# A change to a kernel

A Trainium2 kernel in raw Bass. Each change is traced through the code before it is run; then its result is given, and at the end why.

## The inputs

From the reference program:

~~~python
D_MODEL = 1024
BATCH = 1
SEQ = 256
DEPTH = 1
HEAD_DIM = 64
N_HEADS_A = D_MODEL // (2 * HEAD_DIM)
N_HEADS_B = D_MODEL // (2 * HEAD_DIM)
WIDTH_A = N_HEADS_A * HEAD_DIM
WIDTH_B = N_HEADS_B * HEAD_DIM
MIX_WIDTH = WIDTH_A + WIDTH_B
N_IDX_HEADS = 8
IDX_DIM = 64
TOPK_MAX = 256
D_FF = 2816
N_BUCKETS = 32
MAX_DISTANCE = 128
SPARSE_BLOCK = 32
SB_BLOCK = 128
N_SUBLAYERS = 3
N_MOD = 3 * N_SUBLAYERS
EPS = 1e-6
IN_SIZES = [WIDTH_A, WIDTH_A, WIDTH_A, N_IDX_HEADS * IDX_DIM, IDX_DIM, N_IDX_HEADS,
            WIDTH_B, WIDTH_B, WIDTH_B]
IN_COLS = sum(IN_SIZES)
IN_SPLITS = list(np.cumsum(IN_SIZES)[:-1])
DEPTH_2 = 2
N_A = DEPTH_2 // 2
N_B = DEPTH_2 - N_A
DIFF_HEADS = 8
DIFF_HEAD_DIM = 64
DIFF_V_DIM = 2 * DIFF_HEAD_DIM
DIFF_QK_WIDTH = DIFF_HEADS * 2 * DIFF_HEAD_DIM
DIFF_V_WIDTH = DIFF_HEADS * DIFF_V_DIM
MLA_HEADS = 8
MLA_NOPE = 128
MLA_ROPE = 64
MLA_V = 128
Q_LORA = 384
KV_LORA = 256
D_FF_2 = 4 * D_MODEL
ROPE_THETA = 10000.0
SUBLN_EPS = 1e-5
def setup_inputs(seed=0):
    out = dict(first_inputs(seed))
    for name, value in second_inputs(seed + 1).items():
        if name != "x":
            out[name + "_2"] = value
    return out
def setup_inputs(seed=0):
    import zlib
    import numpy as np
    out = dict(_drawn_inputs(seed))
    spreads = {}
    factors = {'g_out_b': 3.159,
     'attn_norm_g_2': 3.169,
     'lambda_q2_2': 8.0,
     'lambda_k2_2': 6.884,
     'subln_g_2': 4.569,
     'kv_in_norm_g_2': 8.0,
     'kv_norm_g_2': 8.0,
     'q_norm_g_2': 8.0,
     'mlp_norm_g_2': 2.743,
     'final_norm_g_2': 7.879,
     'lambda_q1_2': 6.194,
     'lambda_k1_2': 3.055}
    for name, (base, spread) in spreads.items():
        noise = np.random.default_rng([zlib.crc32(name.encode()), seed]).standard_normal(out[name].shape)
        drawn = base * np.exp(spread * noise) if base else spread * noise
        out[name] = __import__('jax').numpy.asarray(drawn.astype(out[name].dtype))
    for name, factor in factors.items():
        out[name] = (out[name] * factor).astype(out[name].dtype)
    return out
~~~

## The kernel

This version passes the check below. Parts that the changes do not touch are left out, as marked.

~~~python
from collections import Counter, namedtuple
from contextlib import ExitStack
import numpy as np
import concourse.bass as bass
from concourse import mybir
P = 128
D = 1024
T = 256
UW = 1024
CW = 2 * UW
NR = 5
NS = 5
# ... lines 13 to 26 left out
COLS = {}
# ... lines 28 to 30 left out
    COLS[_name] = _at
# ... lines 32 to 41 left out
LAST = 3
# ... lines 43 to 45 left out
        for _ in range(2):
# ... lines 47 to 89 left out
        self.at, self.free = at, []
class Places:
    def __init__(self, items):
        self.items, self.leaving = list(items), []
    def take(self):
        return self.items.pop(0)
    def give(self, place, *free):
        place.free = list(free)
# ... lines 98 to 107 left out
class Side:
    def __init__(self, width, gap=2, cost=0):
        self.width, self.gap, self.cost, self.now = width, gap, cost, 0
        self.waiting, self.active = [], []
    def add(self, part, when=lambda: True):
        self.waiting.append((part, when))
# ... lines 114 to 121 left out
    def begin(self):
        for n, (part, when) in enumerate(self.waiting):
# ... lines 124 to 130 left out
        for _ in range(2):
# ... lines 132 to 135 left out
    def step(self, begin=True):
# ... lines 137 to 139 left out
        at, part = self.active.pop(0)
# ... lines 141 to 146 left out
def schedule():
# ... lines 148 to 151 left out
    def add(kind, **fields):
        key = (kind, *fields)
        if key not in SHAPES:
            SHAPES[key] = namedtuple("Step", ("kind", *fields))
        steps.append(SHAPES[key](kind, *fields.values()))
    def tick(name, n=1):
        counts[name] += n
        return name, counts[name]
# ... lines 160 to 163 left out
    def latest(*tokens):
        best = {}
        for name, value in tokens:
            best[name] = max(value, best.get(name, 0))
        return list(best.items())
    banks = Places([Place(b) for b in range(4, 8)])
    fix = [Place(b) for b in range(4)]
    def open_fix():
        banks.items[:] = banks.items + fix
    def close_fix():
        for b in fix:
            banks.items.remove(b)
# ... lines 176 to 181 stand in the diff
            return
        pos["chunk"] += 1
        free = [t for u in (2 * (n - NR), 2 * (n - NR) + 1) for t in raw_free.get(u, [])]
        add("load", chunk=n, free=latest(*free))
    def feed(until=None, limit=100):
        while not hold and limit and pos["unit"] < (until or len(stream)):
            limit -= 1
            n, w = pos["unit"], pos["split"]
            kind, m = stream[n]
            if kind == "ada":
                k = ada_count[m]
                ada_count[m] += 1
                ada_done[m, k] = tick("ada")
                raw_free[n] = [ada_done[m, k]]
                add("ada", chunk=n // 2, side=n % 2, m=m, k=k)
            elif kind == "pad":
                raw_free[n] = []
            else:
                if w >= NS and w - NS not in released:
# ... lines 201 to 207 stand in the diff
                load_chunk()
    def one_unit():
        hold.clear()
        feed(limit=1)
        hold.append(0)
    def unit(name):
        feed()
        w = pos["used"]
        assert weights[w] == name and w < pos["split"], (weights[w], name)
        pos["used"] += 1
        return w
# ... lines 219 to 223 left out
    def block(b, at, w, parts, between=None):
        cuts = [range(8)] if between is None else [range(0, 4), range(4, 8)]
        for n, ks in enumerate(cuts):
            if n:
                between()
            add("block", b=b.at, free=b.free if n == 0 else [], at=at, w=w, parts=parts.name, tiles=[(k, k) for k in ks],
                ready=[parts.t[k] for k in ks], start=n == 0, stop=n == len(cuts) - 1,
                done="used" if n == len(cuts) - 1 else None)
        return release(w)
    def wide_block(b, w, parts, ks=range(8)):
        add("wide", b=b.at, free=b.free if ks[0] == 0 else [], w=w, ks=list(ks), ready=[parts.t[k] for k in ks],
            start=ks[0] == 0, stop=ks[-1] == 7, done="used" if ks[-1] == 7 else None)
    def last_units(names, meeting, cross, between=None):
        units, meets, done = [], [], [[None, None], [None, None]]
        order = [(n, 0, f) for n in range(LAST) for f in range(2)] + [(n, 1, f) for f in range(2) for n in range(LAST)]
        if not cross.halves:
            order = [(0, 0, 0), (0, 0, 1), (1, 0, 0), (1, 0, 1), (0, 1, 0), (2, 0, 0), (2, 0, 1), (1, 1, 0), (2, 1, 0),
                     (0, 1, 1), (1, 1, 1), (2, 1, 1)]
        for n, i, f in order:
# ... lines 243 to 247 left out
            act, ready = meets[n]
            ends = "used" if (i, f) == (1, 1) else "acc" if n == LAST - 1 else None
# ... lines 250 to 261 left out
    def rows_times(names, chunks, parts, beside=None, cross=None, between=None, lead=None):
# ... lines 263 to 266 left out
        done, start = [[None, None], [None, None]], 0
        def unit_half(n, w, i, act, ready):
            last = n == len(names) - 1
            for f in range(2):
                ends = "used" if (i, f) == (1, 1) else "acc" if last else None
# ... lines 272 to 297 left out
        for n in range(start, len(names)):
# ... lines 299 to 301 left out
            act, ready = pair(chunks[n])
# ... lines 303 to 315 left out
    def rstd(ssq, width, n, eps, after, eps_t=None):
# ... lines 317 to 319 left out
    def normed(src, dst, n, eps, after, eps_t=None):
# ... lines 321 to 329 left out
        return tick("dg")
    def turn(at, chunks, after):
        held = [banks.take() for _ in range(chunks)]
        tok = {}
        for i in range(2):
            for c in range(chunks):
# ... lines 336 to 344 stand in the diff
        return lo
    def part_scaled(held, outs):
        last = {}
        for step in range(len(held) + len(outs) - 1):
            for n, (parts, scale) in enumerate(outs):
                c = step - n
                if 0 <= c < len(held):
                    b, tk = held[c]
                    last[c] = chunk_parts(parts, c, b, last.get(c, tk), (scale[0], scale[1] + c), None, n == len(outs) - 1)
    def ada_columns(m, at, after=()):
        add("mod_add", m=m, at=at, ada=ada_done[m, 7], after=list(after))
        return tick("mod")
    def scale_columns(m, at, g, after=()):
# ... lines 358 to 368 left out
    def gate_back(k, slot, after=()):
        add("gate_back", k=k, slot=slot, sent=gate_sent[0], after=list(after))
        return f"gate{slot}", 16 * (1 + k // 2)
    class Crossing:
        halves = True
        def __init__(self, outs, slot=None, gate=None, table=None, factor=None):
# ... lines 375 to 424 left out
        def ends(self, i):
            self.r[i] = root(self.p[i], self.summed)
        def scale(self, i):
# ... lines 428 to 445 left out
        def split(self, i, *pairs):
# ... lines 447 to 454 left out
        def first(self, done):
# ... lines 456 to 494 left out
        def lead(self):
# ... lines 496 to 499 left out
            feed(limit=1)
            self.split(1, 1)
            if not self.free:
                self.split(0, 2, 3)
            self.split(1, 2, 3)
            feed()
    class Whole(Crossing):
        halves = False
        def part(self, i, f, tok):
            self.done.setdefault(i, {})[f] = tok
# ... lines 510 to 522 stand in the diff
            hold.clear()
            close_fix()
            feed(None, limit)
    class Ending(Crossing):
        def whole(self, i):
            for f in range(2):
# ... lines 529 to 534 left out
        def first(self, done):
# ... lines 536 to 548 left out
        free = hid["free"].pop(s)
# ... lines 550 to 557 left out
        hi, lo = tick("hhi"), tick("hlo")
# ... lines 559 to 568 left out
        free = hid["free"].pop(s)
# ... lines 570 to 579 left out
        hi, lo = tick("hhi"), tick("hlo")
# ... lines 581 to 583 left out
    def first_two(names, parts, lag):
        held, units = [banks.take(), banks.take()], [unit(n) for n in names]
# ... lines 586 to 590 left out
        return held, [release(w) for w in units]
    def rows_first(name, parts, lead):
        done, ts = rows_times([(name + "r", k) for k in range(8)], range(8), parts, lead=lead), []
# ... lines 594 to 611 left out
    def feed_forward(name, blocks, gated, parts, cross, extra=None, made=(), ahead=None, turned=None):
        now = dict(enumerate(made))
        hid["ring"] = 8 if gated else 5
        order = ffn_steps(blocks, len(made), 1 if gated else 2) if turned is None else ffn_steps(blocks, 4, 1, 2)
        for what, j in order[:-LAST]:
            if what == "pair" and j == 5 and turned is not None:
                now.update(turned())
            if what == "down":
                s, ready = now[j]
# ... lines 621 to 634 left out
            elif j not in now:
# ... lines 636 to 640 left out
                else:
                    held, ts = [], []
# ... lines 643 to 660 left out
    for _ in range(NR):
# ... lines 662 to 664 left out
    n1 = Chunks("n1")
    banks.items = [banks.items[n] for n in (3, 0, 1, 2)]
# ... lines 667 to 676 left out
    held = fix + [banks.take() for _ in range(4)]
    for b, names in zip(held[4:], ([], [("silu", 1)], [("silu", 2)], [])):
        b.free = names
# ... lines 680 to 682 left out
    for k in range(8):
# ... lines 684 to 690 left out
        hi, lo = tick("nhi"), tick("nlo" if lane == "dve" else "nlo_p")
        add("first_chunk", k=k, src=zs[k][0:2] if k == 0 else None, full=zs[k][3], cols=t_cols, z=tick("z0"), hi=hi, lane=lane)
        n1.t[k] = [hi, lo]
# ... lines 694 to 702 left out
        order = by_column[k]
# ... lines 704 to 752 left out
        for _ in range(4):
# ... lines 754 to 759 left out
        tk = tick("tab")
# ... lines 761 to 764 left out
        for _ in range(12):
# ... lines 766 to 779 left out
    cross = Crossing([(n1, ("mod", 16), ("mod", 24), lambda: latest(got["sh1"], got["sc1"]))], 0, lambda: got["g0"], "ln")
    feed_forward("ffn0_", DFF // P, True, n1, cross, during_ffn0, made, first_gates)
    rooms = Places([Place(n) for n in range(8)])
    side = Side(5)
# ... lines 784 to 789 left out
        tk = tick("pt")
# ... lines 791 to 799 left out
        tk = tick("pv")
# ... lines 801 to 804 left out
    def index_part():
        t_s = [[], []]
        for hh in range(8):
# ... lines 808 to 812 left out
            add("index", hh=hh, b=b.at, free=b.free, q=t_q[8 + hh // 2], ki=t_ki, full=tk, room=rl.at, room_free=rl.free, relu=t,
                was=list(t_s), wi=wi)
# ... lines 815 to 835 left out
        b, tk = banks.take(), tick("spl")
# ... lines 837 to 847 left out
        b, tk = times_v(pt, "va", 64, 64 * hh, [t, t_va])
# ... lines 849 to 854 left out
        b, tk = banks.take(), tick("stl")
# ... lines 856 to 860 left out
        b2, tk = banks.take(), tick("stc")
# ... lines 862 to 868 left out
        b, tk = times_v(lg, "vb", 64, 64 * hh, [t, t_vb])
# ... lines 870 to 873 left out
    done = rows_times([("in_v", k) for k in range(8)], range(8), n1, modulations, lead=cross.lead)
    t_slot = ("xg", counts["xg"])
    for r_ in rooms.items:
        r_.free = latest(*(t for k in range(8) for t in n1.t[k]))
# ... lines 878 to 886 left out
        tk = tick("acc") if i == 0 else ("used", w + 1)
# ... lines 888 to 923 left out
        side.add(stick_head(hh), lambda hh=hh: ripe(12 + hh // 2, 16 + hh // 2))
# ... lines 925 to 927 left out
        side.add(sparse_head(hh), lambda hh=hh: ripe(hh // 2, 4 + hh // 2) and sel_at and side.now >= sel_at[0] + 3)
# ... lines 929 to 932 left out
        tk = block(b, 0, unit(("in_t", j)), n1, side.nudge)
# ... lines 934 to 951 left out
    cross = Crossing([(n1, ("mod", 0), ("mod", 8), lambda: latest(got["sh2"], got["sc2"]))], 1, lambda: got["g1"], "silu")
# ... lines 953 to 958 left out
    cross = Crossing([(n1, ("cl", COLS["attn_g"]), None, list)], 0, lambda: got["g2"], "ln")
    feed_forward("ffn1_", DFF // P, True, n1, cross, modulations, (), other_gates, turned)
    n2 = Chunks("n2")
# ... lines 962 to 968 left out
        tk = tick("tabs")
# ... lines 970 to 977 left out
        at, t_tables = by
# ... lines 979 to 996 left out
    done = rows_times([("v", k) for k in range(8)], range(8), n1, during_v, lead=cross.lead)
# ... lines 998 to 1009 left out
    def diff_head(hh):
        parts, held = [], [banks.take(), banks.take()]
# ... lines 1012 to 1027 left out
        b, tk = times_v(pt, "vd", P, P * hh, [t, *t_vd])
# ... lines 1029 to 1038 left out
        tk = tick("dot")
# ... lines 1040 to 1042 left out
    side = Side(5)
# ... lines 1044 to 1049 left out
        side.add(diff_head(hh), lambda hh=hh: ripe(hh, 8 + hh) and (hh < 6 or len(halves) > 1))
# ... lines 1051 to 1064 left out
    while banks.leaving:
        side.step(False)
    cross = Whole([(n1, ("cl", COLS["mlp_g"]), None, list)])
    rows_times([("o_a", k) for k in range(8)], range(8), n2, None, cross, between_halves)
    cross.finish()
    def norms_later(cross):
        count = []
        def extra():
            count.append(0)
# ... lines 1074 to 1083 stand in the diff
    for i in range(2):
        e_, (v, t) = stat(), cross.v[i]
# ... lines 1086 to 1092 stand in the diff
            eps, t = eps_of[i]
            b = fix[widths_kv[name][3] + i]
            t = normed((b.at, 0), (i, at), width, eps, [acc_of[name, i]], t)
            b.free = [t]
            ts.append(t)
        return ts
    ckv, cq = Chunks("ckv"), Chunks("cq")
    for name, f, last in [("dkv", f, 1) for f in range(2)] + [("dq", f, 3) for f in range(4)]:
        w = unit((name, f))
        if (name, f) == ("dq", 2):
            hold.append(0)
        parts, per, width, at = widths_kv[name]
# ... lines 1105 to 1121 stand in the diff
    tk = block(b, 0, unit(("dkr", 0)), n1)
    rope = roped(("kr", 0), False, b, tk, 1.0, by_r)
    next(rope)
    t_kn = {}
    for f in range(2):
        w = unit(("ukn", f))
        for g in range(2):
            b = banks.take()
            n = 4 * f + 2 * g
            ends = "used" if g else "acc"
# ... lines 1132 to 1140 left out
    feed(limit=1)
# ... lines 1142 to 1144 left out
    done = rows_times([("ukv", k) for k in range(2)], range(2), ckv)
# ... lines 1146 to 1153 left out
        b, tk = banks.take(), tick("ltl")
# ... lines 1155 to 1164 left out
        b, tk = banks.take(), tick("pv")
# ... lines 1166 to 1169 left out
    side = Side(5, 2, 0.8)
# ... lines 1171 to 1173 left out
        side.add(latent_head(hh), lambda hh=hh: hh in t_qn and ripe(8 + hh, hh // 2))
    units, pend = [], None
    for n, blk in enumerate(UQ_ORDER):
        if n == len(UQ_ORDER) - 3:
            banks.retire(fix)
        b = banks.take()
        for k in range(3):
            m = 3 * n + k
            if m % 8 == 0:
                units.append(unit(("uq", m // 8)))
            w = units[m // 8]
            ends = "used" if m % 8 == 7 or m == 35 else "blk" if k == 2 else None
            add("block", b=b.at, free=b.free if k == 0 else [], at=0, w=w, parts="cq", tiles=[(k, m % 8)], ready=[cq.t[k]],
# ... lines 1187 to 1193 stand in the diff
                if pend is not None and blk % 2 and blk < 8:
                    t_q[pend[0]], born[pend[0]] = next(pend[1]), side.now
                    pend = None
                side.nudge(0.72)
        if blk < 8:
            born[8 + blk], t_q[8 + blk] = side.now, None
            add("latent_q", blk=blk, b=b.at, full=tk)
            t_qn[blk] = t = tick("qna" if blk % 2 else "qnd")
            banks.give(b, t)
        else:
            rope = roped(("qr", blk - 8), True, b, tk, 192.0 ** -0.5, (None, None))
# ... lines 1205 to 1210 stand in the diff
    rows_times([("o_b", k) for k in range(8)], range(8), o2, None, cross, lambda: side.nudge(1.4))
    add("final_load", after=("ltl", counts["ltl"]))
    cross.finish()
    feed_forward("mlp1_", DFF2 // P, False, n1, Ending([], factor=cross), norms_later(cross))
    assert pos["used"] == len(weights), (pos, len(weights))
    return steps
SEMAPHORES = (
    "raw0", "raw1", "raw2", "raw3", "raw4", "crow", "columns", "x0", "x1", "const", "late", "rel", "rows_out", "table_in",
# ... lines 1219 to 1234 left out
    def wait_ge(self, name, value):
        if value > self.seen.get(name, 0):
            self.seen[name] = value
            self.e.wait_ge(self.sems[name], value)
    def room(self, free):
        for name, value in free:
            self.wait_ge(name, value)
class Tiles:
# ... lines 1243 to 1245 left out
        self.raw = sb("raw", [P, NR, CW])
        self.whi = sb("whi", [P, NS, UW], F32R)
        self.wlo = sb("wlo", [P, NS, UW], F32R)
        self.h = sb("h", [P, 2, D])
        self.tmp = sb("tmp", [P, 2, D])
        self.both = sb("both", [P, 2, 8, T], F32R)
# ... lines 1252 to 1263 left out
        self.cl = sb("cl", [P, NCOLS])
        self.mod = sb("mod", [P, 48])
        self.st = sb("st", [P, 400])
# ... lines 1267 to 1290 left out
        self.rows = self.arena[:, 10752:11776].rearrange("p (i w) -> p i w", i=2)
# ... lines 1292 to 1296 left out
    def bank(self, b):
        return self.pacc[:, b, :] if b < 4 else self.psum[b - 4][:, :]
    def const(self, name, rows=P):
# ... lines 1300 to 1306 left out
    def stat(self, at, n=1):
        return self.st[:, at:at + n]
    def factor(self, where):
# ... lines 1310 to 1312 left out
    def unit(self, w, a, b):
        return self.whi[:, w % NS, a:b], self.wlo[:, w % NS, a:b]
    def chunk(self, what, k):
# ... lines 1316 to 1332 left out
    def tokens(self, what, k, i):
        return tuple(a[:, i * P:(i + 1) * P] for a in self.chunk(what, k))
    def pair(self, what, g, i):
        hi, lo = {"n1": (self.nhi, self.nlo)}[what]
# ... lines 1337 to 1342 left out
def sync_program(nc, q, S, m, steps, d):
# ... lines 1344 to 1346 left out
    for st in steps:
        if st.kind == "load":
            q.room(st.free)
            n = st.chunk % NR
            e.dma_start(m.raw[:, n, :], d["stream"][st.chunk]).then_inc(S[f"raw{n}"], 16)
# ... lines 1352 to 1363 left out
def tensor_program(nc, q, S, m, steps):
    e = q.e
    ident, ones = m.const("ident"), m.const("ones")
    def mul(o, a, b, start=False, stop=False):
        return e.matmul(o, a, b, start=start, stop=stop)
    def thrice(o, a, b, start, stop):
        mul(o, a[0], b[0], start)
        mul(o, a[0], b[1])
        return mul(o, a[1], b[0], False, stop)
# ... lines 1373 to 1383 left out
    for st in steps:
        kind = st.kind
        if kind == "first_rows":
            for c in range(8):
                for i in range(2):
# ... lines 1389 to 1391 left out
                    if i:
                        t.then_inc(S["xt"], 1)
        elif kind == "first_blocks":
            x = m.chunk("n1", st.k)
            for four in range(4):
# ... lines 1397 to 1400 left out
                for n, ((a, c), (j, u)) in enumerate(passes):
                    w = st.units[u]
                    q.wait_ge(("hi", "lo")[a], w + 1)
                    q.wait_ge(*st.ready[c])
                    if st.k == 0:
                        q.room(st.free[j])
                    first = st.k == 0 and u == 0 and (a, c) == (0, 0)
# ... lines 1408 to 1410 left out
        elif kind == "first_last":
            x = m.chunk("n1", st.k)
            for u, w in enumerate(st.units):
                for a, c in ((0, 0), (1, 0), (0, 1)):
                    q.wait_ge(("hi", "lo")[a], w + 1)
                    q.wait_ge(*st.ready[c])
                    last = (a, c) == (0, 1)
# ... lines 1418 to 1450 left out
        elif kind == "passes":
            x, order = m.tokens(*st.act, st.i), ((0, 0), (0, 1), (1, 0)) if st.late_x else ((0, 0), (1, 0), (0, 1))
            for n, (a, b) in enumerate(order):
                q.wait_ge(*(st.lo if a else st.hi))
                q.wait_ge("lo" if b else "hi", st.w + 1)
                for f in range(2):
                    if n == 0:
                        q.room(st.free[f])
                    t = mul(m.bank(2 * st.i + f), x[a], m.unit(st.w, 512 * f, 512 * f + 512)[b], st.start and n == 0)
            if st.done:
                t.then_inc(S[st.done], 1)
# ... lines 1462 to 1471 stand in the diff
            q.wait_ge("lo", st.w + 1)
            q.room(st.free)
            q.room(st.ready)
            for c in range(2):
                for k in range(2):
                    tile = 4 * st.g + 2 * c + k
                    t = thrice(m.bank(st.b)[:, c * T:(c + 1) * T], m.unit(st.w, tile * P, tile * P + P), m.chunk("ckv", k), k == 0, k == 1)
# ... lines 1479 to 1486 left out
        elif kind == "turn":
            q.wait_ge(*st.after)
            q.room(st.free)
            e.transpose(m.bank(st.b)[:, st.i * P:(st.i + 1) * P], m.tmp[:, st.i, st.at:st.at + P], ident).then_inc(S["turn"], 1)
        elif kind == "x_turn":
            q.wait_ge(*st.after)
            q.room(st.free)
            rows = {"h": m.h, "tmp": m.tmp}[st.src]
            for c in range(2):
                k = 2 * st.g + c
                t = e.transpose(m.bank(st.b)[:, c * P:(c + 1) * P], rows[:, st.i, k * P:(k + 1) * P], ident)
            t.then_inc(S["xt"], 1)
# ... lines 1499 to 1505 stand in the diff
            q.room(st.bank)
            for i in range(2):
                q.wait_ge(*st.rows[i])
                for c in range(2):
                    j = 2 * st.n + c
                    t = e.transpose(m.bank(st.b)[:, c * T + i * P:c * T + i * P + P], m.rows[:, i, j * P:(j + 1) * P], ident)
# ... lines 1512 to 1626 left out
def scalar_program(nc, q, S, m, steps, d):
# ... lines 1628 to 1630 left out
    e.dma_start(m.cl[:, :], d["cols"]).then_inc(S["columns"], 16)
    e.preload_act_table(ACT.Silu)
    def copy(o, a, **how):
        return e.activation(o, a, ACT.Copy, **how)
    for st in steps:
        kind = st.kind
        if kind == "split":
            c = st.chunk
# ... lines 1639 to 1645 stand in the diff
                e.activation(m.silu_c[:, half(f)], m.bank(4 + f), ACT.Silu).then_inc(S["silu"], 1)
                if f == 0:
                    for i in range(2):
                        q.wait_ge(f"x{i}", 16)
                        e.activation(m.tmp[:, i, :], m.h[:, i, :], ACT.Square, accum_out=m.st[:, i:i + 1]).then_inc(S["hsq"], 1)
            q.wait_ge("const", 16)
            copy(m.identr[:, :], m.const("ident")).then_inc(S["idr"], 1)
        elif kind == "first_rows":
            q.wait_ge(*st.r_t)
            copy(m.tmp[:, 1, :], m.h[:, 1, :], scale=m.stat(st.r + 1)).then_inc(S["arow"], 1)
        elif kind == "columns":
            if st.k:
                k = st.k
                q.wait_ge("columns", 16)
                q.wait_ge(*st.shift)
                e.activation(m.mod[:, 8 + k:9 + k], m.adac[:, k:k + 1], ACT.Identity,
                             bias=m.factor(("cl", COLS["b_ada"] + k))).then_inc(S["cols"], 1)
                q.wait_ge("gain", 1)
                q.wait_ge(*st.scale)
                e.activation(m.mod[:, k:k + 1], m.adac[:, 8 + k:9 + k], ACT.Identity, bias=m.mod[:, 40 + k:41 + k],
                             scale=m.factor(("cl", COLS["g_pre"] + k))).then_inc(S["cols"], 1)
        elif kind == "first_chunk":
# ... lines 1668 to 1672 left out
            e.activation(z, src, ACT.Identity, bias=m.mod[:, 8 + k:9 + k], scale=m.mod[:, k:k + 1]).then_inc(S["z0"], 1)
            q.wait_ge(*st.z)
            copy(m.nhi[:, k, :], z).then_inc(S["nhi"], 1)
        elif kind == "rest_of_rows":
            for c in range(1, 8):
                q.wait_ge(*st.full[c])
                b, at = st.src[c]
                copy(m.zs[:, c, :], m.bank(b)[:, at:at + T]).then_inc(S["zrow"], 1)
# ... lines 1681 to 1684 left out
        elif kind == "hidden_square":
            q.wait_ge(*st.after)
            q.room(st.free)
            copy(m.sg[:, st.m, :], m.bank(st.b)[:, T:2 * T]).then_inc(S["lows"], 1)
        elif kind == "hidden_gated":
            q.wait_ge(*st.t_gate)
            q.room(st.free)
            copy(m.sg[:, st.m, :], m.bank(st.gate)[:, T:2 * T]).then_inc(S["lows"], 1)
            q.wait_ge(*st.t_up)
            copy(m.ul[:, st.m, :], m.bank(st.up)[:, T:2 * T]).then_inc(S["lows"], 1)
            q.wait_ge("sums", st.summed[1] - 1)
            e.activation(m.sg[:, st.m, :], m.sg[:, st.m, :], ACT.Silu).then_inc(S["sg"], 1)
        elif kind == "hidden_parts":
            q.wait_ge(*st.after)
            q.room(st.free)
            copy(m.chunk("hid", st.s)[0], m.hm[:, st.m, :]).then_inc(S["hhi"], 1)
        elif kind == "gated_rows":
            q.wait_ge(*st.gate_t)
            e.activation(m.rows[:, st.i, :], m.bank(st.gate), ACT.Silu).then_inc(S["rsilu"], 1)
        elif kind == "rows_turned":
            q.wait_ge(*st.full)
            q.room(st.free)
            hi = (m.hhi, m.mhi)[st.n]
# ... lines 1708 to 1718 stand in the diff
            e.activation(m.tmp[:, i, at:at + st.n], m.bank(st.src[0])[:, 0:st.n], ACT.Square,
                         accum_out=m.stat(st.ssq)).then_inc(S["nsq"], 1)
        elif kind == "half_square":
            q.wait_ge(*st.after)
            e.activation(m.arena[:, st.junk:st.junk + 512], m.tmp[:, st.i, st.a:st.a + 512], ACT.Square,
# ... lines 1724 to 1749 left out
        elif kind == "write":
# ... lines 1751 to 1753 left out
            copy(a, a, scale=m.stat(st.r)).then_inc(S["wa"], 1)
# ... lines 1755 to 1770 left out
        elif kind == "masks":
            q.wait_ge("late", 16)
            for c in range(3):
                copy(m.causalr[:, c, :], m.const("causal"), scale=float(c != 1)).then_inc(S["masks"], 1)
                copy(m.strictr[:, c, :], m.const("strict"), scale=float(c != 1)).then_inc(S["masks"], 1)
        elif kind == "table_rows":
            q.wait_ge(*st.full)
            copy(m.wk[0:8, 6, :], m.bank(st.b)[0:8, 0:384]).then_inc(S["tabc"], 1)
# ... lines 1779 to 1784 left out
        elif kind == "table_flip":
            q.wait_ge(*st.full)
            copy(m.table[:, half(st.n)], m.bank(st.b)).then_inc(S["tabc"], 1)
        elif kind == "values":
            q.wait_ge(*st.a_t)
            copy(m.va[:, st.i, :], m.bank(st.a)).then_inc(S["va"], 1)
        elif kind == "index_keys":
            q.wait_ge(*st.full)
            q.wait_ge("columns", 16)
            copy(m.kiT, m.bank(st.b)[:, 0:T], scale=m.factor(("cl", COLS["kidx_g"]))).then_inc(S["ki"], 1)
        elif kind == "projected":
            q.wait_ge(*st.full)
            g, n, o = st.j // 4, st.j % 4, m.bank(st.b)[:, 0:T]
            if g == 1:
                copy(m.kaT[:, n, :], o).then_inc(S["qka"], 1)
            elif g == 3:
                copy(m.qbT[:, n, :], o, scale=0.125).then_inc(S["qka"], 1)
            else:
                to = {0: m.qaT, 2: m.qiT, 4: m.kbT}[g]
                q.wait_ge("zero", 2)
                copy(to[LOHI[0], 2 * n, :], o[LOHI[0], :], scale=0.125 if g == 0 else 1.0).then_inc(S["qka"], 1)
# ... lines 1806 to 1817 left out
        elif kind == "p_copy":
            q.wait_ge(*st.full)
            q.room(st.free)
            copy(m.wk[:, st.dst, :], m.bank(st.b)[:, 0:3 * P]).then_inc(S["ptc"], 1)
        elif kind == "stick":
# ... lines 1823 to 1827 left out
            e.activation(lg, lg, ACT.Exp, scale=-1.0).then_inc(S["sta"], 1)
            q.wait_ge("sta", n - 1)
            e.activation(lg, lg, ACT.Ln, bias=1.0).then_inc(S["sta"], 1)
        elif kind == "stick_sums":
            q.wait_ge(*st.full)
            copy(m.wk[:, st.room, :], m.bank(st.b)[:, 0:3 * P]).then_inc(S["stz"], 1)
# ... lines 1834 to 1837 left out
        elif kind == "stick_out":
            q.wait_ge(*st.full)
            a = 512 + 64 * st.hh
            copy(m.tmp[:, :, a:a + 64], m.bank(st.b)[:, 0:P].rearrange("p (i w) -> p i w", i=2)).then_inc(S["outb"], 1)
        elif kind == "rope":
            q.wait_ge(*st.full)
            q.room(st.x_free)
            copy(m.sg[:, st.x, :], m.bank(st.b)[:, 0:T], scale=st.s).then_inc(S["rpx"], 1)
# ... lines 1846 to 1848 left out
        elif kind == "diff_values":
            q.wait_ge(*st.r_t)
            q.wait_ge(*st.full[1])
            copy(m.vd[:, st.i, 512:1024], m.bank(2 * st.i + 1), scale=m.stat(st.r)).then_inc(S["vda"], 1)
# ... lines 1853 to 1858 left out
        elif kind == "key_copy":
            q.wait_ge(*st.full)
            copy(m.kn[:, st.n:st.n + 2, :], m.bank(st.b).rearrange("p (c t) -> p c t", c=2)).then_inc(S["kn"], 1)
        elif kind == "latent_values":
            q.wait_ge(*st.full[1])
            copy(m.vm[:, st.i, 512:1024], m.bank(2 * st.i + 1)).then_inc(S["vma"], 1)
        elif kind == "latent_q" and st.blk % 2:
            q.wait_ge(*st.full)
            copy(m.qn[:, st.blk, :], m.bank(st.b)[:, 0:T], scale=192.0 ** -0.5).then_inc(S["qna"], 1)
def vector_program(nc, q, S, m, steps):
    e = q.e
    ident = m.const("ident")
    def times(o, a, s):
        return e.tensor_scalar(o, a, s, None, ALU.mult)
    def low(o, a, hi):
        return e.tensor_tensor(o, a, hi.bitcast(F32), ALU.subtract)
    for st in steps:
        kind = st.kind
# ... lines 1877 to 1883 stand in the diff
            q.wait_ge("silu", 2)
            src = m.raw[:, c % NR, st.side * UW:(st.side + 1) * UW]
            e.scalar_tensor_tensor(src, src, 1.0, m.silu_c[:, :], ALU.mult, ALU.mult,
                                   accum_out=m.adac[:, k:k + 1]).then_inc(S["ada"], 1)
        elif kind == "rstd":
            q.wait_ge(*st.after)
            v, sums = m.stat(st.v, st.width), m.stat(st.ssq, st.width)
            if st.eps_t:
                q.wait_ge(*st.eps_t)
                e.scalar_tensor_tensor(v, sums, 1.0 / st.n, m.stat(st.eps), ALU.mult, ALU.add).then_inc(S["xv"], 1)
            else:
                e.tensor_scalar(v, sums, 1.0 / st.n, st.eps, ALU.mult, ALU.add).then_inc(S["xv"], 1)
        elif kind in ("root", "inverse"):
# ... lines 1897 to 1901 left out
        elif kind == "first_rows":
            q.wait_ge(*st.r_t)
            times(m.tmp[:, 0, :], m.h[:, 0, :], m.stat(st.r)).then_inc(S["xrow"], 1)
            q.wait_ge("columns", 16)
            b = COLS["b_ada"]
            e.scalar_tensor_tensor(m.mod[:, 40:48], m.cl[:, b + 8:b + 16], 1.0, m.cl[:, COLS["g_pre"]:COLS["g_pre"] + 8], ALU.add,
                                   ALU.mult).then_inc(S["gain"], 1)
        elif kind == "columns":
            if st.k == 0:
                q.wait_ge(*st.shift)
                e.tensor_tensor(m.mod[:, 8:9], m.adac[:, 0:1], m.cl[:, COLS["b_ada"]:COLS["b_ada"] + 1], ALU.add).then_inc(S["cols0"], 1)
                q.wait_ge(*st.scale)
                q.wait_ge("gain", 1)
                e.scalar_tensor_tensor(m.mod[:, 0:1], m.adac[:, 8:9], m.cl[:, COLS["g_pre"]:COLS["g_pre"] + 1], m.mod[:, 40:41],
                                       ALU.mult, ALU.add).then_inc(S["cols0"], 1)
        elif kind == "first_chunk":
            if st.lane == "dve":
                q.wait_ge(*st.hi)
                low(m.nlo[:, st.k, :], m.zs[:, st.k, :], m.nhi[:, st.k, :]).then_inc(S["nlo"], 1)
        elif kind == "hidden":
# ... lines 1922 to 1924 left out
            e.tensor_tensor(m.hm[:, st.m, :], m.sg[:, st.m, :], m.bank(b)[:, at:at + T], ALU.mult).then_inc(S["hm"], 1)
        elif kind == "hidden_square":
# ... lines 1927 to 1930 left out
            e.scalar_tensor_tensor(u, u, 0.0, u, ALU.max, ALU.mult).then_inc(S["hm"], 1)
        elif kind == "hidden_gated":
# ... lines 1933 to 1937 left out
            e.tensor_tensor(m.hm[:, st.m, :], m.sg[:, st.m, :], m.ul[:, st.m, :], ALU.mult).then_inc(S["hm"], 1)
        elif kind == "hidden_parts":
            q.wait_ge(*st.hi)
            hi, lo = m.chunk("hid", st.s)
            low(lo, m.hm[:, st.m, :], hi).then_inc(S["hlo"], 1)
        elif kind == "gated_rows":
            q.wait_ge(*st.silu)
            q.wait_ge(*st.up_t)
            rows = m.rows[:, st.i, :]
            e.tensor_tensor(rows, rows, m.bank(st.up), ALU.mult).then_inc(S["rgate"], 1)
        elif kind == "rows_turned":
            q.wait_ge(*st.hi)
            hi, lo = ((m.hhi, m.hlo), (m.mhi, m.mlo))[st.n]
            low(lo[:, 0:2, :], m.bank(st.b).rearrange("p (c t) -> p c t", c=2), hi[:, 0:2, :]).then_inc(S["hlo"], 1)
# ... lines 1952 to 1958 stand in the diff
                low(lo, o, hi).then_inc(S["plo"], 1)
        elif kind == "normed":
            q.wait_ge(*st.after)
            i, at = st.dst
            times(m.tmp[:, i, at:at + st.n], m.bank(st.src[0])[:, 0:st.n], m.stat(st.r)).then_inc(S["nrm"], 1)
        elif kind == "diagonal":
            q.wait_ge(*st.after)
            q.room(st.free)
            times(m.dg[:, st.i, :], ident, m.stat(st.r)).then_inc(S["dg"], 1)
        elif kind == "x_gated":
# ... lines 1969 to 1971 left out
            e.tensor_tensor(m.tmp[:, st.i, w], m.bank(2 * st.i + st.f), m.gates[:, st.slot, w], ALU.mult).then_inc(S["xg"], 1)
# ... lines 1973 to 1976 left out
        elif kind in ("x_scaled_add", "x_gated_add"):
# ... lines 1978 to 1981 left out
            e.scalar_tensor_tensor(o, a, m.stat(st.r), o, ALU.mult, ALU.add).then_inc(S["xnew"], 1)
# ... lines 1983 to 1986 left out
        elif kind == "x_split":
# ... lines 1988 to 1992 left out
            low(lo, z, hi).then_inc(S["xlo"], 1)
        elif kind == "final":
# ... lines 1995 to 1997 left out
            e.tensor_tensor(m.tmp[:, st.i, w], m.h[:, st.i, w], m.fg[:, w], ALU.mult).then_inc(S["fin"], 1)
# ... lines 1999 to 2003 left out
        elif kind == "mod_add":
# ... lines 2005 to 2007 left out
            e.tensor_tensor(m.mod[:, st.at:st.at + 8], m.adac[:, 8 * st.m:8 * st.m + 8], m.cl[:, b:b + 8], ALU.add).then_inc(S["mod"], 1)
        elif kind == "mod_gain":
            q.wait_ge(*st.after)
            o, g = m.mod[:, st.at:st.at + 8], COLS["g_pre"] + st.g
            e.scalar_tensor_tensor(o, o, 1.0, m.cl[:, g:g + 8], ALU.add, ALU.mult).then_inc(S["mod"], 1)
        elif kind == "gate_gain":
            q.wait_ge(*st.after)
            o, g = m.mod[:, 40:48], COLS["g_post"] + 8 * st.k
            e.scalar_tensor_tensor(o, o, st.factor, m.cl[:, g:g + 8], ALU.mult, ALU.mult).then_inc(S["mod"], 1)
# ... lines 2017 to 2034 left out
        elif kind == "index":
            q.wait_ge(*st.relu)
            q.wait_ge("wi", 2)
            for i in range(2):
# ... lines 2039 to 2043 left out
                e.scalar_tensor_tensor(o, m.wk[:, st.room, a:a + n], m.stat(c), base, ALU.mult, ALU.add).then_inc(S["score"], 1)
# ... lines 2045 to 2052 left out
        elif kind == "select":
            a, n = keys(st.i)
            q.room(st.score)
            e.tensor_scalar(m.selr[:, a:a + n], m.hm[:, st.i, 0:n], BETWEEN, NEG, ALU.is_ge, ALU.mult).then_inc(S["sel"], 1)
            q.wait_ge(*st.kept)
            ends = m.selr[:, a + n - P:a + n]
            e.tensor_tensor(ends, ends.bitcast(F32), m.const("causal"), ALU.min).then_inc(S["sel"], 1)
# ... lines 2060 to 2086 left out
        elif kind == "stick_sums":
            q.wait_ge(*st.copied)
            lg = m.wk[:, st.room, :]
            e.tensor_tensor(lg, lg, m.bank(st.b2)[:, 0:3 * P], ALU.subtract).then_inc(S["std"], 1)
        elif kind == "subln_gain":
            times(m.mod[:, 32:33], m.factor(("cl", COLS["subln_g"])), 1.0 - LAMBDA0).then_inc(S["g8"], 1)
        elif kind == "rope_tables":
            q.wait_ge(*st.full)
            for n, name in enumerate(("cos", "sin")):
                at = st.at + n * T
                e.tensor_tensor(m.arena[:, at:at + T], m.bank(st.b)[:, 0:T], m.const(name), ALU.mult).then_inc(S["tabd"], 1)
        elif kind == "rope_end":
# ... lines 2099 to 2103 left out
            e.tensor_tensor(o, m.bank(st.b)[:, T:2 * T], sine, ALU.mult).then_inc(S["rps"], 1)
# ... lines 2105 to 2111 left out
        elif kind == "lambda":
            q.wait_ge("lamrow", 16)
            l4, lp = m.lrow.rearrange("p (a d) -> p a d", a=4), m.arena[:, 10496:10624].rearrange("p (a d) -> p a d", a=2)
            e.tensor_tensor(lp, l4[:, 0:4:2, :], l4[:, 1:4:2, :], ALU.mult).then_inc(S["lam"], 1)
# ... lines 2116 to 2119 left out
            e.tensor_tensor(nl, m.stat(st.le + 1), m.stat(st.le), ALU.subtract).then_inc(S["lam"], 1)
            q.wait_ge("lam", 3)
            e.tensor_scalar(nl, nl, LAMBDA0, None, ALU.subtract).then_inc(S["lam"], 1)
# ... lines 2123 to 2147 left out
        elif kind == "eps":
            q.wait_ge(*st.after)
            e.tensor_scalar(m.stat(st.e), m.stat(st.v), EPS, None, ALU.mult).then_inc(S["eps"], 1)
# ... lines 2151 to 2164 left out
def gpsimd_program(nc, q, S, m, steps):
# ... lines 2166 to 2173 left out
    def power(r, v, width):
        ex = m.mod[:, 39:40] if width == 1 else m.mod[:, 39:40].to_broadcast([P, width])
        e.tensor_tensor(m.stat(r, width), m.stat(v, width), ex, ALU.pow).then_inc(S["xr"], 1)
    for st in steps:
        kind = st.kind
# ... lines 2179 to 2184 left out
        elif kind == "first_chunk":
            if st.lane == "pool":
                q.wait_ge(*st.hi)
                k = st.k
                e.tensor_tensor(m.nlo[:, k, :], m.zs[:, k, :], m.nhi[:, k, :].bitcast(F32), ALU.subtract).then_inc(S["nlo_p"], 1)
        elif kind == "masks":
            q.wait_ge("late", 16)
        elif kind == "rope":
# ... lines 2193 to 2196 left out
            e.tensor_tensor(m.hm[:, st.y, :], m.sg[:, st.x, :], m.rope_table(st.at, "cos"), ALU.mult).then_inc(S["rpy"], 1)
# ... lines 2198 to 2202 left out
        S = {name: ctx.enter_context(nc.semaphore("s_" + name)) for name in SEMAPHORES}
# ... lines 2204 to 2271 left out
    src["dkr"] = tiles_T(np.concatenate([w[:, 256:320], w[:, 256:320]], axis=1))
# ... lines 2273 to 2283 left out
    for n, (kind, j) in enumerate(plan):
# ... lines 2285 to 2330 left out
~~~

## The check

Each version is built for the chip and then run in the instruction-level simulator with its race detector on. The run must end, and the outputs must be finite and agree with the reference within bounds. A version can fail by a data race, a semaphore race, a deadlock, NaN or inf, wrong values, a read of memory that it has not written, or a refusal by the build. The simulator fills memory that was never written with NaN and refuses most reads of bytes that still belong to an earlier tile.

## Change 1, to the kernel above

~~~diff
--- before.py
+++ after.py
@@ -176,6 +176,14 @@
     pos = {"chunk": 0, "unit": 0, "used": 0, "split": 0}
     released, raw_free, hold = set(), {}, []
     ada_count, ada_done = Counter(), {}
+    def gains_of(kind, m):
+        if kind == "dkv":
+            return [(256 * k, 256, COLS["kv_in_g"] + 4 * m + k) for k in range(4)]
+        if kind == "dq":
+            return [(384 * k, 384, COLS["attn_g"] + 8 + 2 * m + k) for k in range(2)]
+        if kind == "dkr":
+            return [(P * k, P, COLS["kv_in_g"] + k) for k in range(8)]
+        return []
     def load_chunk():
         n = pos["chunk"]
         if 2 * n >= len(stream):
@@ -201,7 +209,7 @@
                     return
                 tick("hi")
                 raw_free[n] = [tick("lo")]
-                add("split", chunk=n // 2, side=n % 2, w=w)
+                add("split", chunk=n // 2, side=n % 2, w=w, gains=gains_of(kind, m))
                 pos["split"] += 1
             pos["unit"] += 1
             if n % 2:
@@ -336,9 +344,9 @@
                 add("turn", b=held[c].at, free=held[c].free, i=i, at=at + c * P, after=after[i])
                 tok[c] = tick("turn")
         return [(held[c], tok[c]) for c in range(chunks)]
-    def chunk_parts(parts, k, b, tk, s=None, s_t=None, give=True):
+    def chunk_parts(parts, k, b, tk, s=None, s_t=None, give=True, at=0, mate=()):
         hi, lo = tick("phi"), tick("plo")
-        add("part", parts=parts.name, k=k, b=b.at, after=tk, scale=s, scale_t=s_t, hi=hi)
+        add("part", parts=parts.name, k=k, b=b.at, at=at, after=tk, mate=list(mate), scale=s, scale_t=s_t, hi=hi)
         if give:
             banks.give(b, lo)
         parts.t[k] = [lo]
@@ -510,13 +518,26 @@
             self.update(i, f)
         def second(self, done):
             pass
-        def finish(self, first=False, limit=100):
+        def finish_pairs(self, limit):
+            held, tok = [banks.take() for _ in range(4)], {}
+            for i, c in ([(0, c) for c in range(7)] + [(1, c) for c in range(4)] + [(0, 7)] +
+                         [(1, c) for c in range(4, 8)]):
+                add("w_turn", b=held[c // 2].at, at=c % 2 * T, free=held[c // 2].free, i=i, c=c, after=self.rows[i][c // 4])
+                if i:
+                    tok[c] = tick("xt")
+            (parts, _, _, _), = self.outs
+            for c in (0, 2, 1, 3, 4, 6, 5, 7):
+                mate = parts.t[c - 1] if c % 2 else []
+                chunk_parts(parts, c, held[c // 2], tok[c | 1], give=c % 2, at=c % 2 * T, mate=mate)
+            hold.clear()
+            feed(None, limit)
+        def finish(self, limit=100):
             four = [banks.take() for _ in range(4)]
-            held = fix[0:2] + four + fix[2:4] if first else four + fix
+            held = four + fix
             tok = {}
             for i, c in ([(0, c) for c in range(7)] + [(1, c) for c in range(4)] + [(0, 7)] +
                          [(1, c) for c in range(4, 8)]):
-                add("w_turn", b=held[c].at, free=held[c].free, i=i, c=c, after=self.rows[i][c // 4])
+                add("w_turn", b=held[c].at, at=0, free=held[c].free, i=i, c=c, after=self.rows[i][c // 4])
                 if i:
                     tok[c] = tick("xt")
             part_scaled([(b, tok[c]) for c, b in enumerate(held)], [(parts, scale) for parts, scale, _, _ in self.outs])
@@ -1074,10 +1095,9 @@
             if len(count) == 8:
                 cross.norms(False)
         return extra
-    cross, was = Whole([(n1, ("cl", COLS["kv_in_g"]), None, list), (n2, ("cl", COLS["attn_g"] + 8), None, list)],
-                       factor=cross), cross
+    cross, was = Whole([(n1, None, None, list)], factor=cross), cross
     feed_forward("mlp0_", DFF2 // P, False, n1, cross, norms_later(was))
-    cross.finish(True, 2)
+    cross.finish_pairs(2)
     cross.norms()
     t_diag = diagonals_of(cross)
     eps_of = []
@@ -1086,7 +1106,7 @@
         add("eps", e=e_, v=v, after=t)
         eps_of.append((e_, tick("eps")))
     feed()
-    widths_kv, acc_of = {"dkv": (n1, 4, T, 0), "dq": (n2, 2, 384, 2)}, {}
+    widths_kv, acc_of = {"dkv": (n1, 4, T, 0), "dq": (n1, 2, 384, 2)}, {}
     def low_norm(name, width, at):
         ts = []
         for i in range(2):
@@ -1105,17 +1125,18 @@
         for i in range(2):
             b = fix[at + i]
             ends = "used" if i else "acc" if f == last else None
-            add("low", i=i, b=b.at, free=b.free if f == 0 else [], w=w, parts=parts.name, chunks=range(per * f, per * f + per),
-                ready=[parts.t[per * f + k] for k in range(per)], width=width, start=f == 0, stop=f == last, done=ends)
+            order = (0, 2, 1, 3) if per == 4 else (0, 1)
+            add("low", i=i, b=b.at, free=b.free if f == 0 else [], w=w, parts=parts.name, per=per * f, order=order,
+                ready=[parts.t[per * f + k] for k in order], width=width, start=f == 0, stop=f == last, done=ends)
             if ends:
                 acc_of[name, i] = release(w) if i else tick("acc")
         if (name, f) == ("dq", 3):
             part_scaled(turn(0, 2, t_ckv), [(ckv, ("cl", COLS["kv_g"]))])
+        if (name, f) == ("dkv", 1):
+            t_ckv = low_norm("dkv", T, 0)
         feed()
         if (name, f) == ("dq", 1):
             by_r = scaled_tables(t_diag, 11264)
-        if (name, f) == ("dkv", 1):
-            t_ckv = low_norm("dkv", T, 0)
     t_cq = low_norm("dq", 384, 512)
     one_unit()
     b = banks.take()
@@ -1187,7 +1208,6 @@
                 start=k == 0, stop=k == 2, done=ends)
             if ends == "used":
                 tk = release(w)
-                feed()
             elif ends:
                 tk = tick("blk")
             if k == 1:
@@ -1205,6 +1225,7 @@
             next(rope)
             pend = (blk - 8, rope)
         side.nudge(0.36)
+        feed()
     while banks.leaving:
         side.step(False)
     cross = Whole([(n1, ("cl", COLS["mlp_g"] + 8), None, list)])
@@ -1462,10 +1483,10 @@
         elif kind == "low":
             q.wait_ge("lo", st.w + 1)
             q.room(st.free)
-            for n, k in enumerate(st.chunks):
+            for n, k in enumerate(st.order):
                 q.room(st.ready[n])
-                t = thrice(m.bank(st.b)[:, 0:st.width], m.tokens(st.parts, k, st.i), m.unit(st.w, n * st.width, (n + 1) * st.width),
-                           st.start and n == 0, st.stop and n == len(st.chunks) - 1)
+                t = thrice(m.bank(st.b)[:, 0:st.width], m.tokens(st.parts, st.per + k, st.i),
+                           m.unit(st.w, k * st.width, (k + 1) * st.width), st.start and n == 0, st.stop and n == len(st.order) - 1)
             if st.done:
                 t.then_inc(S[st.done], 1)
         elif kind == "latent_keys":
@@ -1499,7 +1520,8 @@
         elif kind == "w_turn":
             q.wait_ge(*st.after)
             q.room(st.free)
-            t = e.transpose(m.bank(st.b)[:, st.i * P:(st.i + 1) * P], m.h[:, st.i, st.c * P:(st.c + 1) * P], ident)
+            o = m.bank(st.b)[:, st.at + st.i * P:st.at + (st.i + 1) * P]
+            t = e.transpose(o, m.h[:, st.i, st.c * P:(st.c + 1) * P], ident)
             if st.i:
                 t.then_inc(S["xt"], 1)
         elif kind == "rows_turned":
@@ -1639,7 +1661,14 @@
             q.wait_ge(f"raw{c % NR}", 16 * (c // NR + 1))
             if st.w >= NS:
                 q.wait_ge("used", st.w - NS + 1)
-            copy(m.whi[:, st.w % NS, :], m.raw[:, c % NR, st.side * UW:(st.side + 1) * UW]).then_inc(S["hi"], 1)
+            hi, raw = m.whi[:, st.w % NS, :], m.raw[:, c % NR, st.side * UW:(st.side + 1) * UW]
+            if st.gains:
+                q.wait_ge("columns", 16)
+                for at, n, g in st.gains:
+                    t = copy(hi[:, at:at + n], raw[:, at:at + n], scale=m.cl[:, g:g + 1])
+                t.then_inc(S["hi"], 1)
+            else:
+                copy(hi, raw).then_inc(S["hi"], 1)
         elif kind == "opening":
             for f in range(2):
                 q.wait_ge("acc", f + 1)
@@ -1708,11 +1737,12 @@
             copy(hi[:, 0:2, :], m.bank(st.b).rearrange("p (c t) -> p c t", c=2)).then_inc(S["hhi"], 1)
         elif kind == "part":
             q.wait_ge(*st.after)
+            q.room(st.mate)
             if st.scale_t:
                 q.wait_ge(*st.scale_t)
             hi = m.chunk(st.parts, st.k)[0]
             how = {"scale": m.factor(st.scale)} if st.scale else {}
-            copy(hi, m.bank(st.b)[:, 0:T], **how).then_inc(S["phi"], 1)
+            copy(hi, m.bank(st.b)[:, st.at:st.at + T], **how).then_inc(S["phi"], 1)
         elif kind == "normed_sq":
             q.room(st.after)
             i, at = st.dst
@@ -1877,7 +1907,14 @@
         if kind == "split":
             q.wait_ge("hi", st.w + 1)
             c, s = st.chunk, st.w % NS
-            low(m.wlo[:, s, :], m.raw[:, c % NR, st.side * UW:(st.side + 1) * UW], m.whi[:, s, :]).then_inc(S["lo"], 1)
+            hi, lo, raw = m.whi[:, s, :], m.wlo[:, s, :], m.raw[:, c % NR, st.side * UW:(st.side + 1) * UW]
+            if st.gains:
+                for at, n, g in st.gains:
+                    t = e.scalar_tensor_tensor(lo[:, at:at + n], raw[:, at:at + n], m.cl[:, g:g + 1], hi[:, at:at + n].bitcast(F32),
+                                               ALU.mult, ALU.subtract)
+                t.then_inc(S["lo"], 1)
+            else:
+                low(lo, raw, hi).then_inc(S["lo"], 1)
         elif kind == "ada":
             c, k = st.chunk, 8 * st.m + st.k
             q.wait_ge(f"raw{c % NR}", 16 * (c // NR + 1))
@@ -1952,7 +1989,7 @@
         elif kind == "part":
             q.wait_ge(*st.hi)
             hi, lo = m.chunk(st.parts, st.k)
-            o = m.bank(st.b)[:, 0:T]
+            o = m.bank(st.b)[:, st.at:st.at + T]
             if st.scale:
                 e.scalar_tensor_tensor(lo, o, m.factor(st.scale), hi.bitcast(F32), ALU.mult, ALU.subtract).then_inc(S["plo"], 1)
             else:
~~~

### Trace

1. The diff, hunk by hunk.
 - `gains_of`: per unit kind, a list of (column, width, `cl` column).
 - `add("split", ..., gains=...)`: a new field on the weight split.
 - `chunk_parts`: new `at` and `mate`; the part step carries both.
 - `finish_pairs`: four banks, two 256-column chunks each; `finish` loses `first` and uses `at=0`.
 - The mlp0 `Whole` has one output, n1, unscaled; `finish_pairs(2)` replaces `finish(True, 2)`.
 - `widths_kv["dq"]` reads n1 instead of n2.
 - `low` gets `per` and `order`; `low_norm("dkv")` moves before `feed()`.
 - The `uq` loop's `feed()` moves to the end of each block.
 - Engine code: `low`, `w_turn`, `split` (scalar and vector), `part` (scalar and vector).

2. `gains_of` indices. A unit has UW = 1024 columns. For "dkv", 4 pieces of 256; m is 0 or 1, so chunks 0..7 meet `kv_in_g + 4m + k`. For "dq", m in 0..3, two pieces of 384, columns 0..767; chunks 2m+k reach 0..7 with `attn_g + 8`, the offset the old second output used. For "dkr", 8 pieces of 128. The `low` loop names chunk `st.per + k` with per = 4f or 2f and weight columns k·width, so the gain folded into piece k is that of chunk per+k. Gain is per contraction row, which is the partition in both the activation chunk and the weight, so x·g·W is kept.

3. The "dq" unit has 1024 columns, and only 0..767 are now written to `whi` and `wlo`; 768..1023 keep a prior unit's data. `low` for "dq" reads k·384 to 384(k+1), at most 768, so no stale column is read.

4. Layout of "dkr": `src["dkr"] = tiles_T(concat of two 64-column halves)`, a [1024,128] matrix. `block(b, 0, unit(("dkr", 0)), n1)` uses tiles (k, k) for k in 0..7: tile k at columns 128k with contraction chunk k. The dkr gain over k matches `kv_in_g + k`. The partition in that tile is the contraction row, since the weight is the stationary operand against the chunk of n1 and the output is transposed. Gain per partition holds.

5. Who else reads n1 between mlp0 and the next overwrite? Question: does some unit other than dkv, dq and dkr multiply the now unscaled n1? Printed users are dkv, dq and dkr; the old n2 with attn_g was used by dq only as printed. Later `ukn` and `ukv` use ckv, `uq` uses cq. Kinds elsewhere are "v", "o_a", "in_v" and so on. If `kind` of first-layer streams included "dkv" there would be a clash, but none of the layer 1 names is "dkv", "dq" or "dkr". In `feed`, `kind, m = stream[n]`, and `weights[w] == name` with names like ("dkv", f), so m = f. This closes.

6. Scalar split ordering. The loop issues several `copy` calls and only the last increments `hi`. ScalarE is in-order, and the last completion follows earlier ones on a strict FIFO queue; the semaphore reaches w+1 once. `q.wait_ge("columns", 16)` is on the ACT queue. The cl DMA increments `columns` by 16, so it is waited correctly. The vector code reads `m.cl` with no `columns` wait, but vector waits `columns` in `first_rows`, printed earlier, and waits `hi` at w+1 as well, which follows.

7. Vector split. `e.scalar_tensor_tensor(lo, raw, m.cl, hi.bitcast(F32), mult, subtract)` gives raw·g − hi. Inputs raw and hi both start at partition 0. Same shape as the existing `part` form with `m.factor`. The raw release is `raw_free[n] = [tick("lo")]`: the vector's last instruction, after scalar by `hi`. The `whi` slot reuse waits on `used`; `wlo` overwriting follows via `hi`. Only the last of four increments `lo`; matmul waits `lo`. Vector completions are FIFO. The race detector might treat unsemaphored earlier instructions of one engine as unordered; the passing kernel has the same pattern: `transpose` in `x_turn` increments only on the last, and on ACT no example is printed. Per-engine FIFO is what the Trainium skill's PSUM page states for ScalarE and VectorE queues, so an increment on the last follows the earlier ones.

8. `finish_pairs` banks. Four banks from the normal pool of 4, two chunks in each: 512 fp32 = one 2 KiB bank. Turn order: i=0 c=0..6, i=1 c=0..3, (0,7), i=1 c=4..7. Four `xt` ticks then four: tok[c] for c = 0..7 in that order, matching issue order on the PE. `free=held[c // 2].free` is waited by each turn, the bank's earlier free, so the second turn's wait is a repeat.

9. Bank conflicts: TensorE writes while ACT or DVE reads the same bank. Bank 0 holds c=0,1. `chunk_parts` is called in order 0, 2, 1, 3 and waits tok[c|1]: c=0 waits tok[1], the last write to bank 0. c=2 waits tok[3], after all writes of bank 1. c=4 and 6 wait tok[5] and tok[7]; (0,7) is before (1,7). PE writes are closed.

10. ACT against DVE in one bank: c=0: ACT reads half 0, then DVE reads half 0 after `hi`. c=1: ACT waits `mate = parts.t[0]`, the `plo` of c=0, so it starts after DVE finished. DVE for c=1 waits `hi` of c=1. Mate lists hold one (name, value) token, so `q.room` fits. Call order 0,2,1,3 means parts.t[0] exists before c=1, and parts.t[4] before c=5. `phi` and `plo` tick in issue order on their engines.

11. `give=c % 2`: the bank is given back with c odd's `lo`. That `lo` follows the c even `lo` on DVE, and its `hi` on ACT. Bank reuse waits for it. Chunks are each given once: four gives for four takes. `q.wait_ge(*st.after)` with tok a pair ("xt", n): fine.

12. n1 overwritten: WAR with the mlp0 hidden matmuls reading n1. These ended before the rows of `self.rows` were computed: the last units need hidden chunks, themselves from n1 products, and PE turns follow in order. The old code wrote n1 here too. n2 is simply not written.

13. Does anything read n2.t or n2 as a place later? `n2` uses after are unseen, though overlapping buffers would gain freedom. The old `fix[0:2]` use is dropped, so `fix[n].free` for the fixed banks now comes from mlp0's accumulators. `close_fix` in the old `finish` removed fix from `banks.items`; finish_pairs has no `close_fix()`. Question: did the first path need it? In the old first=True path, `four` taken, held included fix; part_scaled with give on the last output gave all 8 banks back into... `Places.give` sets `place.free` and, per unprinted lines, appends; then `close_fix` removes fix. In the new path fix never enters items, so no close is wanted. `finish` still has fix given and closed.

14. fix free values: after mlp0, fix[i] banks are read by the gated/x steps; does `fix[b].free` carry those reads? The lines that set it (Whole.update) are left out. Old `finish` put `free=held[c].free` on w_turns into fix, so that list must cover or be ordered by rows, as the h rows depend on DVE reads of those banks: w_turn waits `self.rows`, whose values come from all bank reads. In the new path, PE waits all four `self.rows` tokens before `low` on the same queue, so `low` is behind the fix reads. One exception is a later square reading the accumulator; the printed `norms()` works on h rows or tmp.

15. `low` order for per=4: (0,2,1,3), start at n==0, stop at n==3; ready list is in the same order. For fix banks: dkv uses fix[0..1], dq fix[2..3]. `b.free if f == 0`. Width 256 or 384 within a bank.

16. Precision and eps: h rows unscaled; gain g is factored into weights, e.g. kv_in g times 8. The hi/lo split of raw·g keeps fp32-like products. `hi` is rounded F32R by ACT, and `lo` = raw·g − hi. Equal accuracy to the old path. The old part scaled by g with `("cl", ...)` likewise.

17. `low_norm("dkv")` moved before `feed()`. It adds normed steps on DVE and ACT ahead of splits. It needs `acc_of["dkv", i]`, set within the same iteration, and `eps_of`, already built. The PE work it waits on uses units already split: dkv 0 and 1. No wait on later splits: dq's split waits `used` from PE, and PE needs only earlier parts. No cycle.

18. The moved `feed()` in `uq`: previously after a release of unit m//8 == full; now per block, 12 blocks of 3. Question: is a needed unit unsplit? `unit()` calls `feed()` first, and released w's are known. `feed` stops when w − NS is not released, so split count rises only in time. Splits wait for `used`, emitted by prior PE steps. No deadlock.

19. `finish_pairs` is entered while `hold` may be set; `hold.clear()` then `feed(None, limit)` keeps the old tail with limit 2. `self.outs` unpacks one 4-tuple: `(n1, None, None, list)`. `Whole` construction with a None scale: `Crossing.__init__` is left out, and `scale`/`lead` use of outs is not in the Whole path as printed. `chunk_parts` with s=None takes the vector `else` branch `low(lo, o, hi)`, present.

20. Callers of `cross.finish()` remain positional-free: no `first` user remains in print. Other "part" adders go through `chunk_parts`; a `w_turn` or `split` adder in unseen lines would make a shape without the new field, and no such adder is printed.

21. Forecast. No fault was found. The riskiest new access is ACT reading the second half of a shared bank while DVE reads the first; `q.room(st.mate)` closes it. The next is `low` entering the fix banks without turns in between, ordered by the rows waits on the PE queue. The forecast is a pass, with residual doubt over left-out free lists.

Verdict before the run: it passes the check (chance of passing: 77 in 100).

### Result

The version passed the check. It also gave the right result on a Trainium2 chip.

## Why change 1 passed

A near version failed with a data race:

~~~text
PsumBankConflict: PSUM bank conflict (core 0): DVE READ(ps6) and the earlier Activation READ(ps6) both use PSUM bank 2, partitions 0-31, and nothing orders them: the earlier instruction is Activation instruction #810 and engine DVE is only synchronized with Activation instructions through #809.
Prior Instruction I-9103 : ACT Activation out=[dt.float32r@both_set+256:[[4096, 128], [1, 256]]] in=[dt.float32@ps6_set+256:[[512, 128], [1, 256]], 0, 1, 0] func=ActivationFunctionType.Copy  update:S[s_phi]++1
[cut]
~~~

From that version to this one (the hunks that bear on the fault; 2 others are left out):

~~~diff
--- before.py
+++ after.py
@@ -345,7 +345,7 @@
                 tok[c] = tick("turn")
         return [(held[c], tok[c]) for c in range(chunks)]
-    def chunk_parts(parts, k, b, tk, s=None, s_t=None, give=True, at=0):
+    def chunk_parts(parts, k, b, tk, s=None, s_t=None, give=True, at=0, mate=()):
         hi, lo = tick("phi"), tick("plo")
-        add("part", parts=parts.name, k=k, b=b.at, at=at, after=tk, scale=s, scale_t=s_t, hi=hi)
+        add("part", parts=parts.name, k=k, b=b.at, at=at, after=tk, mate=list(mate), scale=s, scale_t=s_t, hi=hi)
         if give:
             banks.give(b, lo)
@@ -527,6 +527,7 @@
                     tok[c] = tick("xt")
             (parts, _, _, _), = self.outs
-            for c in range(8):
-                chunk_parts(parts, c, held[c // 2], tok[c | 1], give=c % 2, at=c % 2 * T)
+            for c in (0, 2, 1, 3, 4, 6, 5, 7):
+                mate = parts.t[c - 1] if c % 2 else []
+                chunk_parts(parts, c, held[c // 2], tok[c | 1], give=c % 2, at=c % 2 * T, mate=mate)
             hold.clear()
             feed(None, limit)
@@ -1736,4 +1738,5 @@
         elif kind == "part":
             q.wait_ge(*st.after)
+            q.room(st.mate)
             if st.scale_t:
                 q.wait_ge(*st.scale_t)
~~~

`finish_pairs` puts two 256-column chunks in each of four PSUM banks. `part` then has ScalarE read a chunk for its high part and VectorE read the same chunk for its low part, so the danger is ScalarE on one half of a bank while VectorE is on the other. TensorE is out of the way, because `tok[c | 1]` names the last transpose into the bank.

The near version ran the chunks as `range(8)` with no `mate`. Its message names a ScalarE Copy reading the upper half (`ps6_set+256`) and a VectorE read of the same bank, synchronised with ScalarE only through #809 while the Copy is #810. The VectorE read is likely chunk 0's low part, which waits only for chunk 0's `hi`.

Here chunk 1 carries `mate = parts.t[0]`, and `q.room(st.mate)` holds its ScalarE read until chunk 0's `plo`; chunk 1's VectorE read waits for its own `hi`. The four reads of each bank become a chain. The order `(0, 2, 1, 3, ...)` puts another bank's chunk between the two mates, and `parts.t[c - 1]` exists before each odd chunk.

The rule comes from the message and from the Trainium skill's PSUM page: two engines on one bank and quadrant collide, reads against reads and disjoint columns included.

The trace in hindsight. The forecast was right. Step 10 decided it: it found the half-bank overlap of ScalarE and VectorE and closed it with `mate`, the very line that separates the near version; step 9 closed the TensorE side. At least three statements are false as written. Step 7 says "Only the last of four increments `lo`"; `gains_of` gives four pieces for "dkv", two for "dq" and eight for "dkr", and the last of each increments. Step 11 says "Chunks are each given once"; it is each bank that is given once, with its odd chunk. Step 14 cites "the printed `norms()`", but only calls of `norms` are printed, so what it reads was not shown. Steps 13 and 14 rested on left-out lines for `give` and for the fixed banks' free lists, and step 5 took the readers of n1 from the printed lines. The pass shows no fault from these on the tested run. The chip run gave the right result as well.

To carry over. When a change packs two chunks into one PSUM bank and two engines read each chunk, check that every read of the bank by one engine is ordered against every read by the other, for example by having the second chunk's first reader wait for the first chunk's last reader, since reads of disjoint columns in one bank and quadrant still collide.
